# A change to a kernel

A Trainium2 kernel in Tile. Each change is traced through the code before it is run; then its result is given, and at the end why.

## The inputs

From the reference program:

~~~python
D_MODEL = 1024
BATCH = 1
SEQ = 2048
DEPTH = 2
GRID_W = 64
CTX_LEN = 256
N_MIXERS = 2
N_RWKV = (DEPTH + N_MIXERS - 1) // N_MIXERS
N_MLA = DEPTH // N_MIXERS
NORM_EPS = 1e-6
RWKV_HEAD = 64
RWKV_HEADS = D_MODEL // RWKV_HEAD
DECAY_LORA = 64
ICLR_LORA = 64
GN_EPS = 64e-5
N_DIR = 2
MLA_HEADS = 16
QK_NOPE = 64
QK_ROPE = 32
V_HEAD = 64
Q_LORA = 384
KV_LORA = 256
MLA_GATE = MLA_HEADS * V_HEAD
MLA_IN = Q_LORA + KV_LORA + QK_ROPE + MLA_GATE
ROPE_THETA = 10000.0
Q_BLOCK = 128
kernel_name = 'hybrid_rwkv7_mla_dit_prefix'
_drawn_inputs = setup_inputs
def setup_inputs(seed: int = 0) -> dict:
    key = jax.random.key(seed)
    ks = iter(jax.random.split(key, 40))
    nrm = lambda shape, scale: scale * jax.random.normal(next(ks), shape, jnp.float32)
    D, NR, NM = D_MODEL, N_RWKV, N_MLA
    return {
        'x': nrm((BATCH, SEQ, D), 1.0),
        'c': nrm((BATCH, D), 1.0),
        'ctx': nrm((BATCH, CTX_LEN, D), 1.0),
        'c_ctx': nrm((D,), 1.0),
        'norm_g': 1.0 + nrm((DEPTH, D), 0.05),
        'mod_w': nrm((DEPTH, D, 3 * D), 0.5 * D ** -0.5),
        'mod_b': nrm((DEPTH, 3 * D), 0.05),
        'rwkv_mu': jax.random.uniform(next(ks), (NR, 6, D), jnp.float32),
        'rwkv_w_in': nrm((NR, 4, D, D), D ** -0.5),
        'rwkv_w0': jax.random.uniform(next(ks), (NR, N_DIR, D), jnp.float32, -6.0, -1.0),
        'rwkv_w1': nrm((NR, N_DIR, D, DECAY_LORA), D ** -0.5),
        'rwkv_w2': nrm((NR, N_DIR, DECAY_LORA, D), 0.5 * DECAY_LORA ** -0.5),
        'rwkv_a0': nrm((NR, N_DIR, D), 0.1),
        'rwkv_a1': nrm((NR, N_DIR, D, ICLR_LORA), D ** -0.5),
        'rwkv_a2': nrm((NR, N_DIR, ICLR_LORA, D), 0.5 * ICLR_LORA ** -0.5),
        'rwkv_k_k': 0.85 + nrm((NR, D), 0.05),
        'rwkv_k_a': 1.0 + nrm((NR, D), 0.05),
        'rwkv_r_k': nrm((NR, RWKV_HEADS, RWKV_HEAD), 0.1),
        'rwkv_lnx_g': 1.0 + nrm((NR, D), 0.05),
        'rwkv_lnx_b': nrm((NR, D), 0.02),
        'rwkv_w_out': nrm((NR, D, D), D ** -0.5),
        'mla_w_in': nrm((NM, D, MLA_IN), D ** -0.5),
        'mla_q_norm_g': 1.0 + nrm((NM, Q_LORA), 0.05),
        'mla_w_qb': nrm((NM, Q_LORA, MLA_HEADS * (QK_NOPE + QK_ROPE)), Q_LORA ** -0.5),
        'mla_kv_norm_g': 1.0 + nrm((NM, KV_LORA), 0.05),
        'mla_w_kvb': nrm((NM, KV_LORA, MLA_HEADS * (QK_NOPE + V_HEAD)), KV_LORA ** -0.5),
        'mla_w_out': nrm((NM, MLA_GATE, D), MLA_GATE ** -0.5),
        'final_g': 1.0 + nrm((D,), 0.05),
    }
def setup_inputs(seed=0):
    import zlib
    import numpy as np
    out = dict(_drawn_inputs(seed))
    spreads = {}
    factors = {'ctx': 3.32,
     'c_ctx': 4.531,
     'norm_g': 3.912,
     'rwkv_w1': 8.0,
     'rwkv_w2': 8.0,
     'rwkv_a0': 8.0,
     'rwkv_k_k': 3.102,
     'rwkv_k_a': 3.37,
     'rwkv_lnx_g': 8.0,
     'rwkv_lnx_b': 8.0,
     'mla_q_norm_g': 8.0,
     'mla_w_qb': 4.229,
     'mla_kv_norm_g': 8.0}
    for name, (base, spread) in spreads.items():
        noise = np.random.default_rng([zlib.crc32(name.encode()), seed]).standard_normal(out[name].shape)
        drawn = base * np.exp(spread * noise) if base else spread * noise
        out[name] = __import__('jax').numpy.asarray(drawn.astype(out[name].dtype))
    for name, factor in factors.items():
        out[name] = (out[name] * factor).astype(out[name].dtype)
    return out
~~~

## The kernel

This version passes the check below. Parts that the changes do not touch are left out, as marked.

~~~python
import math
from contextlib import ExitStack
import numpy as np
import concourse.bass as bass
import concourse.bacc as _bacc
import concourse.tile as _tile
from concourse import mybir
from concourse.bass_utils import run_bass_kernel_spmd
F32 = mybir.dt.float32
F32R = mybir.dt.float32r
AF = mybir.ActivationFunctionType
ALU = mybir.AluOpType
PSUM = bass.MemoryType.PSUM
DRAM = bass.MemoryType.DRAM
P = 128
D = 1024
KT = 8
NCTX = 256
SEQ = 2048
T = NCTX + SEQ
NH = 16
HD = 64
C = 32
NCH = T // C
SB = 128
NSB = T // SB
CPS = SB // C
KAPPA = math.exp(-0.5)
BLOCKS = [(0, NCTX)] + [(NCTX + 512 * i, 512) for i in range(4)]
QL = 384
KVL = 256
QKD = 96
# ... lines 33 to 38 stand in the diff
    "mod_w": (2, D, 3 * D), "mod_b": (2, 3 * D), "rwkv_mu": (1, 6, D), "rwkv_w_in": (1, 4, D, D),
    "rwkv_w0": (1, 2, D), "rwkv_w1": (1, 2, D, 64), "rwkv_w2": (1, 2, 64, D), "rwkv_a0": (1, 2, D),
    "rwkv_a1": (1, 2, D, 64), "rwkv_a2": (1, 2, 64, D), "rwkv_k_k": (1, D), "rwkv_k_a": (1, D),
    "rwkv_r_k": (1, 16, 64), "rwkv_lnx_g": (1, D), "rwkv_lnx_b": (1, D), "rwkv_w_out": (1, D, D),
    "mla_w_in": (1, D, 1696), "mla_q_norm_g": (1, QL), "mla_w_qb": (1, QL, 1536),
    "mla_kv_norm_g": (1, KVL), "mla_w_kvb": (1, KVL, 2048), "mla_w_out": (1, D, D), "final_g": (D,),
}
def _consts():
    p = np.arange(128)
    ident = np.eye(128, dtype=np.float32)
    ind = np.zeros((128, 8, 32), np.float32)
    indt = np.zeros((128, 8, 128), np.float32)
    for f in range(8):
        ind[p, f, 2 * (f // 4) + p // 64] = 1.0
        indt[32 * (f % 4) + 2 * (f // 4) + p // 64, f, p] = 1.0
    smask = np.broadcast_to((np.arange(512) % C != 0).astype(np.float32), (128, 512))
    s = ((p % 64) % 32)[:, None]
    t = np.arange(32)[None, :]
    isk = (p % 64 < 32)[:, None]
    masks = []
    for d in range(2):
        ts, tr = (t, t) if d == 0 else (31 - t, 31 - t)
        sk = s if d == 0 else 31 - s
        ak = np.where(isk, (sk < t).astype(np.float32), 0.0)
        ar = np.where(isk, sk <= tr, s <= tr).astype(np.float32)
        masks.append(np.concatenate([ak, ar], 1).astype(np.float32))
    eye2 = (p[:, None] % 64 == np.arange(64)[None, :]).astype(np.float32)
    ones = np.ones((128, 128), np.float32)
    parts = {"ident": ident, "ind": ind.reshape(128, 256), "indt": indt.reshape(128, 1024), "smask": smask,
             "amask": np.concatenate(masks, 1), "eye2": eye2, "ones": ones}
    off, cols = {}, []
    n = 0
    for k, v in parts.items():
        off[k] = (n, v.shape[1])
        n += v.shape[1]
        cols.append(v.astype(np.float32))
    return np.ascontiguousarray(np.concatenate(cols, 1)), off
def _rope_tables():
    row = np.repeat(np.arange(SEQ // GRID_W), GRID_W).astype(np.float32)
    col = np.tile(np.arange(GRID_W), SEQ // GRID_W).astype(np.float32)
    inv = (1.0 / (np.float32(10000.0) ** (np.arange(0, 16, 2, dtype=np.float32) / np.float32(16)))).astype(np.float32)
    ang = np.concatenate([row[:, None] * inv, col[:, None] * inv], -1).astype(np.float32)
    cos, sin = np.cos(ang).astype(np.float32), np.sin(ang).astype(np.float32)
    ct = np.concatenate([cos, cos], 1).T
    st = np.concatenate([-sin, sin], 1).T
    return np.ascontiguousarray(np.concatenate([ct, st], 0))
_CONST, _COFF = _consts()
_ROPE = _rope_tables()
def rev(ap, n):
    return bass.AP(ap.tensor, ap.offset + n - 1, [ap.ap[0], [-1, n]])
def revlast(ap):
    step, n = ap.ap[-1]
    return bass.AP(ap.tensor, ap.offset + step * (n - 1), [list(x) for x in ap.ap[:-1]] + [[-step, n]])
def chunked(ap):
    return ap.rearrange("p (c t) -> p c t", t=C)
class Build:
    def __init__(self, nc, tc, ins, out):
        self.nc, self.tc, self.ins, self.out = nc, tc, ins, out
        self.dbg = {}
        self.gcol = {}
    def run(self, upto=99):
        nc, tc = self.nc, self.tc
        with ExitStack() as es:
            self.dp = es.enter_context(tc.tile_pool(name="dram", bufs=1, space=DRAM))
            self.cp = es.enter_context(tc.tile_pool(name="persist", bufs=1))
            self.scratch()
            self.params()
            if upto >= 1:
                self.mod(0)
                self.hidden()
            if upto >= 2:
                with ExitStack() as sv:
                    self.solve_pool(sv)
                    self.project()
                    if upto >= 3:
                        self.scan()
            if upto >= 5:
                self.mla_project()
            if upto >= 6:
                self.attention()
# ... lines 119 to 126 left out
    def scratch(self):
# ... lines 128 to 139 left out
        self.h2T = self.scr("h2T", [KT, P, T])
# ... lines 141 to 198 left out
    def mod_gen(self, l, sp, pp):
# ... lines 200 to 206 left out
        for kt in range(KT):
# ... lines 208 to 213 left out
            yield 5
# ... lines 215 to 259 left out
    def hidden(self):
        nc, ins = self.nc, self.ins
        with self.tc.tile_pool(name="hid_sb", bufs=2) as sp, self.tc.tile_pool(name="hid_ps", bufs=4, space=PSUM) as pp:
            for t0, W in BLOCKS:
                nt = W // P
                src = ins["ctx"][0] if t0 == 0 else ins["x"][0, t0 - NCTX:t0 - NCTX + W, :]
                vi = 1 if t0 == 0 else 0
# ... lines 267 to 285 left out
                nc.sync.dma_start(self.hT[:, :, t0:t0 + W].rearrange("k p t -> p k t"), ht[:, :, :W])
    def project(self):
# ... lines 288 to 291 left out
        with ExitStack() as es:
            bp = es.enter_context(tc.tile_pool(name="pr_big", bufs=1))
# ... lines 294 to 303 left out
            for t0, W in BLOCKS:
                self.project_block(t0, W, bp, wp, tp, pp, ind, indt, smask, w2d)
                if t0 == 0:
# ... lines 307 to 348 left out
    def project_block(self, t0, W, bp, wp, tp, pp, ind, indt, smask, w2d):
        nc, ins, col = self.nc, self.ins, self.col
        lo_edge, hi_edge = t0 in (0, NCTX), t0 + W in (NCTX, T)
        nch = W // C
        c0 = t0 // C
        hb = bp.tile([P, KT, 514], F32, name="hb")
        a, b = (1 if lo_edge else 0), (W + 1 if hi_edge else W + 2)
        nc.sync.dma_start(hb[:, :, a:b], self.hT[:, :, t0 - 1 + a:t0 - 1 + b].rearrange("k p t -> p k t"))
# ... lines 357 to 496 left out
        nc.sync.dma_start(self.bon[:, t0:t0 + W], bo[:, :W])
        lh, ll = lerp_split(2)
        for f in range(KT):
# ... lines 500 to 504 left out
            nc.sync.dma_start(self.vT[f, :, t0:t0 + W], vt[:, :W])
# ... lines 506 to 510 left out
            for e in range(2):
                nc.sync.dma_start(self.vtok[t0:t0 + W, e, f, :].rearrange("(n p) d -> p n d", p=P), vk[:, :W // P, e * 64:(e + 1) * 64])
        for k in range(KT):
            L = lerp(3, k)
            nc.sync.dma_start(self.L3[k, :, t0:t0 + W], L[:, :W])
    def wstream(self, fb, srcs, depth):
        it = iter(srcs)
        q = []
        for _ in range(depth):
            src = next(it, None)
            if src is not None:
                q.append(self.filler_w(fb, src))
        while q:
            yield q.pop(0)
            src = next(it, None)
# ... lines 526 to 537 left out
    def gate_filler(self, fb, pp):
# ... lines 539 to 541 left out
        for t0 in blocks:
            W = min(GB, T - t0)
            lh = fb.tile([P, KT, GB], F32R, name="f_h")
            ll = fb.tile([P, KT, GB], F32R, name="f_l")
            for k in range(KT):
                L = fb.tile([P, GB], F32, name="f_a", bufs=3)
                nc.sync.dma_start(L[:, :W], self.L3[k, :, t0:t0 + W])
                self.split(lh[:, k, :W], ll[:, k, :W], L[:, :W], nc.vector if k % 2 else nc.gpsimd)
            yield 2
            for f in range(KT):
                hi, lo = next(ws)
# ... lines 553 to 557 left out
                nc.sync.dma_start(self.G2[f, :, t0:t0 + W], th)
                yield W / 100
    def presplit_wout(self, fb):
        nc, ins = self.nc, self.ins
        self.wod = self.scrr("wod", [KT, P, 2, KT * P])
        for f in range(KT):
# ... lines 564 to 566 left out
            yield 5
    def wo_stream(self, fb, fs, depth):
# ... lines 569 to 571 left out
        for j in range(len(fs) + depth):
# ... lines 573 to 576 left out
            if j >= depth:
                w = q.pop(0)
                yield w[:, 0], w[:, 1]
    def ro_load(self, fb, b):
        nc = self.nc
        st = {"t0": b * FB}
# ... lines 583 to 601 left out
        nc.scalar.activation(vv, vv, AF.Sqrt, scale=1.0 / HD, bias=self.r_eps)
        nc.vector.reciprocal(vv, vv)
        st["yn"] = []
        for i in range(2):
            y, y1 = ys[i]
            vb = v[:, i, :].rearrange("p (c q) -> p c q", c=4).unsqueeze(3).to_broadcast([P, 4, 4, HD])
            nc.vector.tensor_tensor(y1.rearrange("p a b d -> p (a b d)").rearrange("p (q c d) -> p c q d", q=4, c=4), y, vb, ALU.mult)
            st["yn"].append(y1.rearrange("p a b d -> p (a b d)"))
        bo = fb.tile([P, FB], F32, name="r_sq")
        nc.sync.dma_start(bo, self.bon[:, b * FB:(b + 1) * FB])
        st["bh"] = fb.tile([P, FB], F32R, name="r_bh")
        st["bl"] = fb.tile([P, FB], F32R, name="r_bl")
        self.split(st["bh"], st["bl"], bo)
        return st
    def ro_feat(self, fb, pp, st):
        nc, col = self.nc, self.col
        t0, yn = st["t0"], st["yn"]
        oh = st["oh"] = fb.tile([P, KT, FB], F32R, name="f_h")
        ol = st["ol"] = fb.tile([P, KT, FB], F32R, name="f_l")
        for f in range(KT):
            vt = fb.tile([P, FB], F32, name="r_vt", bufs=3)
            nc.sync.dma_start(vt, self.vT[f, :, t0:t0 + FB])
            g = fb.tile([P, FB], F32, name="r_g", bufs=2)
            nc.sync.dma_start(g, self.G2[f, :, t0:t0 + FB])
            pt = pp.tile([P, 2, FB], F32, name="ps_g")
            for i in range(2):
                nc.tensor.matmul(pt[:, 0, i * P:(i + 1) * P], yn[i][:, f * P:(f + 1) * P], self.ident, is_transpose=True)
            nc.tensor.matmul(pt[:, 1, :], self.r_indt[:, f, :], st["bh"], start=True, stop=False)
            nc.tensor.matmul(pt[:, 1, :], self.r_indt[:, f, :], st["bl"], start=False, stop=True)
            nc.vector.tensor_tensor(vt, vt, pt[:, 1, :], ALU.mult)
            nc.vector.scalar_tensor_tensor(vt, pt[:, 0, :], col["lg"][:, f:f + 1], vt, ALU.mult, ALU.add)
            nc.vector.scalar_tensor_tensor(vt, vt, col["lb"][:, f:f + 1], g, ALU.add, ALU.mult)
            self.split(oh[:, f, :], ol[:, f, :], vt, nc.gpsimd)
            yield 1.0
    def ro_out(self, fb, pp, st, ws):
        nc, ins = self.nc, self.ins
        t0 = st["t0"]
        ctxb = t0 < NCTX
        vi = st["vi"] = 1 if ctxb else 0
        src = ins["ctx"][0] if ctxb else ins["x"][0, t0 - NCTX:t0 - NCTX + FB, :]
        xt = []
        for i in range(2):
            xi = fb.tile([P, D], F32, name="r_x", bufs=2)
            nc.sync.dma_start(xi, src[i * P:(i + 1) * P, :])
            xt.append(xi)
        x1 = st["x1"] = fb.tile([P, KT, FB], F32, name="r_x1")
        acc = st["acc"] = fb.tile([P, FB], F32, name="r_acc")
        yield 0
        for f in range(KT):
            hi, lo = next(ws)
            ps = pp.tile([P, 2, FB], F32, name="ps_g")
            for i in range(2):
                nc.tensor.matmul(ps[:, 1, i * P:(i + 1) * P], xt[i][:, f * P:(f + 1) * P], self.ident, is_transpose=True)
            self.mm3(ps[:, 0, :], hi, lo, st["oh"], st["ol"], FB)
            nc.scalar.copy(x1[:, f, :], ps[:, 1, :])
            nc.vector.scalar_tensor_tensor(x1[:, f, :], ps[:, 0, :], self.gcol[0][:, f, vi:vi + 1], x1[:, f, :], ALU.mult, ALU.add)
            if f == 0:
                nc.scalar.activation(acc, x1[:, f, :], AF.Square)
            else:
                sq = fb.tile([P, FB], F32, name="r_sq")
                nc.scalar.activation(sq, x1[:, f, :], AF.Square)
                nc.gpsimd.tensor_tensor(acc, acc, sq, ALU.add)
            yield 2.6
        if not ctxb:
            nc.sync.dma_start(self.x1T[:, :, t0 - NCTX:t0 - NCTX + FB].rearrange("k p t -> p k t"), x1)
    def ro_norm(self, fb, pp, st):
        nc = self.nc
        t0, vi, x1 = st["t0"], st["vi"], st["x1"]
        sst = pp.tile([P, 2, FB], F32, name="ps_g")
        for i in range(2):
            nc.tensor.matmul(sst[:, 0, i:i + 1], st["acc"][:, i * P:(i + 1) * P], self.ones_c[:, 0:1], start=True, stop=True)
        r = self.rstd(fb, sst[:, 0, 0:2], 2, 1.0 / D, 1e-6)
        dg = []
        for i in range(2):
            dg.append(fb.tile([P, P], F32, name=f"r_dg{i}"))
            nc.gpsimd.tensor_scalar(dg[i], self.ident, r[:, i:i + 1], None, ALU.mult)
        yield 0.2
        pr = pp.tile([P, 2, FB], F32, name="ps_g")
        for i in range(2):
            nc.tensor.matmul(pr[:, 0, i * P:(i + 1) * P], self.ones_c, dg[i], start=True, stop=True)
# ... lines 682 to 691 stand in the diff
        ws = self.wo_stream(fb, [f for _ in order for f in range(KT)], 2)
        prev = iter(())
# ... lines 694 to 711 stand in the diff
            prev = self.ro_norm(fb, pp, st)
        yield from prev
    @staticmethod
    def natb(d, n):
        return n if d == 0 else ((1 - n) if n < 2 else (19 - n))
    def solve_pool(self, es):
        self.svp = es.enter_context(self.tc.tile_pool(name="solve", bufs=1, side="right"))
        self.Nd = [self.scr(f"Nd{i}", [P, 32, 32]) for i in range(2)]
        self.TT = {}
    def solve(self, n):
        nc, sp, Nd = self.nc, self.svp, self.Nd
        JS = 10
        L = sp.tile([P, 32, 32], F32, name="Lt")
        for d in range(2):
            nc.sync.dma_start(L[d * 64:(d + 1) * 64].rearrange("p s t -> p (s t)"), self.Ld[d][self.natb(d, n)])
        Na = sp.tile([P, JS, 32], F32, name="Na")
        Nb = sp.tile([P, 32 - JS, 32], F32, name="Nb")
        nc.gpsimd.memset(Na, 0.0)
        nc.gpsimd.memset(bass.AP(Na.tensor, Na.offset, [Na.ap[0], [33, JS]]), 1.0)
        nc.gpsimd.memset(Nb, 0.0)
        nc.gpsimd.memset(bass.AP(Nb.tensor, Nb.offset + JS, [Nb.ap[0], [33, 32 - JS]]), 1.0)
        for s in range(31):
            for eng, N, j0, j1 in ((nc.vector, Na, 0, min(s + 1, JS)), (nc.gpsimd, Nb, JS, s + 1)):
                k = j1 - j0
                if k <= 0:
                    continue
                w = 31 - s
                tmp = sp.tile([P, 256 if j0 == 0 else 128], F32, name="tmpa" if j0 == 0 else "tmpb")
                tv = tmp[:, :k * w].rearrange("p (j t) -> p j t", t=w)
                eng.tensor_tensor(tv, N[:, 0:k, s:s + 1].to_broadcast([P, k, w]),
                                  L[:, s, s + 1:32].unsqueeze(1).to_broadcast([P, k, w]), ALU.mult)
                eng.tensor_tensor(N[:, 0:k, s + 1:32], N[:, 0:k, s + 1:32], tv, ALU.add)
            if s % 4 == 3:
                yield
        nc.sync.dma_start(Nd[n % 2][:, 0:JS, :], Na)
        nc.sync.dma_start(Nd[n % 2][:, JS:32, :], Nb)
        if n > 0:
            self.load_tt(n)
        yield
    def load_tt(self, n):
        nc = self.nc
        tt = self.ttp.tile([P, 2, 4, 4, 32], F32, name="tt", bufs=2)
        for d in range(2):
            for cls in range(4):
                l0 = d * 64 + cls * 16
                nc.sync.dma_start(tt[32 * cls:32 * cls + 32, d].rearrange("j q g t -> j (q g) t"),
                                  self.Nd[n % 2][l0:l0 + 16].rearrange("w j t -> j w t"))
        self.TT[n] = tt
    def scan(self):
        nc, ins, tc = self.nc, self.ins, self.tc
        JS = 10
        HP_CHAIN, HP_AA = 3000, 1500
        with ExitStack() as es:
            bp = es.enter_context(tc.tile_pool(name="sc_big", bufs=1))
            sp = es.enter_context(tc.tile_pool(name="sc_sb", bufs=2))
            pp = es.enter_context(tc.tile_pool(name="sc_ps", bufs=2, space=PSUM))
            es.enter_context(tc.manual_schedule(engines={mybir.EngineType.PE}))
            amask = bp.tile([P, 2, 64], F32, name="amask")
            o, n = _COFF["amask"]
            nc.sync.dma_start(amask.rearrange("p a b -> p (a b)"), ins["consts"][:, o:o + n])
            eye2 = bp.tile([P, 64], F32, name="eye2")
            o, n = _COFF["eye2"]
            nc.sync.dma_start(eye2, ins["consts"][:, o:o + n])
            BIG = [[bp.tile([P, NH, 2, 128], F32, name=f"big{d}{i}") for i in range(2)] for d in range(2)]
            for i in range(2):
                for d in range(2):
                    for e in range(2):
                        for cc in range(2):
                            eng = nc.vector if (i + cc) % 2 else nc.gpsimd
                            eng.tensor_copy(BIG[d][i][e * 64:(e + 1) * 64, e::2, 1, cc * 64:(cc + 1) * 64],
                                            eye2[e * 64:(e + 1) * 64, :].unsqueeze(1).to_broadcast([64, 8, 64]))
            SVU = [[bp.tile([P, 2, 8, 64], F32, name=f"svu{d}{i}") for i in range(2)] for d in range(2)]
            for d in range(2):
                for i in range(2):
                    nc.gpsimd.memset(SVU[d][i], 0.0)
            KBh = {}
            def nat(d, i):
                n, cc = i // CPS, i % CPS
                return self.natb(d, n) * CPS + (cc if d == 0 else 3 - cc)
            def big(d, i):
                return BIG[d][(i // 2) % 2], (nat(d, i) % 2) * 64
# ... lines 793 to 808 left out
            def aa(i):
                for d in range(2):
# ... lines 811 to 813 left out
                    for half in range(2):
# ... lines 815 to 826 left out
                        yield
            solve, TT = self.solve, self.TT
            def step(i, aag, fillin):
# ... lines 830 to 838 left out
                    for h in range(NH):
                        r = slice(32 * (h % 4), 32 * (h % 4) + 32)
                        nc.tensor.matmul(xp[r, h // 4, :], B[:, h, 0, k:k + 32], S[:, h % 2, h // 2, :], start=True, stop=True)
                    X[d] = sp.tile([P, 4, 64], F32, name="xs")
                    nc.scalar.copy(X[d], xp)
                def u_of(d):
                    (B, k), S = BK[d], SV[d]
                    up = pp.tile([P, 4, 64], F32, name="ps_xu", bufs=2)
                    for h in range(NH):
                        cls, q = h % 4, h // 4
                        r = slice(32 * cls, 32 * cls + 32)
                        nc.tensor.matmul(up[r, q, :], tt[r, d, q, cs[d] % 4, :], X[d][r, q, :], start=True, stop=True)
                    for cls in range(4):
                        e = cls % 2
                        ur = slice(96, 128) if e == 0 else slice(32, 64)
                        dst = S[ur, e, cls // 2:8:2, :]
                        if cls < 2:
                            nc.vector.tensor_copy(dst, up[32 * cls:32 * cls + 32, :, :])
                        else:
                            nc.scalar.copy(dst, up[32 * cls:32 * cls + 32, :, :])
                def s_of(d):
                    (B, k), S, c = BK[d], SV[d], cs[d]
                    nx = SVU[d][(i + 1) % 2]
                    ps = pp.tile([P, 8, 64], F32, name="ps_s", bufs=1)
                    for h in range(NH):
                        e = h % 2
                        nc.tensor.matmul(ps[e * 64:(e + 1) * 64, h // 2, :], B[:, h, 1, k:k + 64], S[:, e, h // 2, :], start=True, stop=True)
                    for e in range(2):
                        r = slice(e * 64, (e + 1) * 64)
                        nc.vector.tensor_tensor(nx[r, e, :, :], ps[r, :, :], self.EC[d][r, :, c:c + 1].to_broadcast([64, 8, 64]), ALU.mult)
                def y_of(d):
                    (B, k), S, c = BK[d], SV[d], cs[d]
                    yp = pp.tile([P, 4, 64], F32, name="ps_xu", bufs=2)
                    for h in range(NH):
                        cls, q = h % 4, h // 4
                        nc.tensor.matmul(yp[32 * cls:32 * cls + 32, q, :], B[:, h, 0, k + 32:k + 64], S[:, h % 2, h // 2, :], start=True, stop=True)
                    ys = sp.tile([P, 4, 64], F32, name="ys")
                    nc.scalar.copy(ys, yp)
                    nc.sync.dma_start(self.yd[d][c // 8][c % 8].rearrange("k t x -> (k t) x"), ys.rearrange("p q d -> p (q d)"))
                    if i + 2 < NCH:
                        load_v(d, i + 2)
                def hp(fn, d):
                    with tc.high_priority(HP_CHAIN):
                        fn(d)
                hp(x_of, 0)
                hp(x_of, 1)
                hp(u_of, 0)
                next(aag, None)
                hp(u_of, 1)
                rate = self.fill_rate[0 if i < 47 else 1] / 3
                fillin(rate)
                if not last:
                    hp(s_of, 0)
                next(aag, None)
                hp(y_of, 0)
                fillin(rate)
                if not last:
                    hp(s_of, 1)
                next(aag, None)
                hp(y_of, 1)
                fillin(rate)
            def run_all(g):
                for _ in g:
                    pass
            def filler():
                with tc.tile_pool(name="sc_m", bufs=1, side="right") as fb:
                    yield from self.mod_gen(1, fb, pp)
                with tc.tile_pool(name="sc_f", bufs=1, side="right") as fb:
                    yield from self.gate_filler(fb, pp)
                    yield from self.presplit_wout(fb)
                with tc.tile_pool(name="sc_r", bufs=1, side="right") as fb:
                    self.ones_c = fb.tile([P, P], F32, name="ones_c")
                    nc.vector.memset(self.ones_c, 1.0)
                    self.r_eps = fb.tile([P, 1], F32, name="r_eps")
                    nc.vector.memset(self.r_eps, 64e-5)
                    self.r_indt = self.load_indt(fb, fb, "f_w", bufs=3)
                    order = ((0, 8), (4, 47), (5, 47), (3, 55), (6, 55), (2, 63), (7, 63), (1, 71), (8, 71))
                    yield from self.readout_filler(fb, pp, order)
            self.credit = 0.0
            fill = filler()
# ... lines 919 to 925 stand in the diff
                for i in range(2):
                    load_v(d, i)
            load_half(0)
            run_all(aa(0))
            run_all(aa(1))
            load_half(1)
            sol = None
            for i in range(NCH):
                n, cc = i // CPS, i % CPS
                self.now = i
                aag = aa(i + 2) if i + 2 < NCH else iter(())
                step(i, aag, fillin)
                if i % 2 == 1 and i // 2 + 2 < NCH // 2:
                    load_half(i // 2 + 2)
                if cc == 0 and n + 1 < NSB:
                    sol = solve(n + 1)
                if sol is not None:
                    for _ in range(3):
                        next(sol, None)
                    if cc == 3:
                        run_all(sol)
                        sol = None
                run_all(aag)
            self.now = 99
            run_all(fill)
    fill_rate = (5.4, 10.5)
    def load_wres(self, pool, src, kt, n, name, stage):
        nc = self.nc
        hi = pool.tile([P, kt, n], F32R, name=name + "_hi")
        lo = pool.tile([P, kt, n], F32R, name=name + "_lo")
        for k in range(kt):
            for m in range(0, n, 1024):
                w = min(1024, n - m)
                raw = stage.tile([P, 1024], F32, name="wstage")
                nc.sync.dma_start(raw[:, :w], src[k * P:(k + 1) * P, m:m + w])
                nc.scalar.copy(hi[:, k, m:m + w], raw[:, :w])
                nc.gpsimd.tensor_tensor(lo[:, k, m:m + w], raw[:, :w], hi[:, k, m:m + w].bitcast(F32), ALU.subtract)
        return hi, lo
    def gate_rows(self, pool, l, i, name):
        nc = self.nc
        g = pool.tile([P, D], F32, name=name)
        nc.sync.dma_start(g, self.gates[l][i:i + 1, :].to_broadcast([P, D]))
        nc.vector.tensor_scalar(g, g, 0.5, None, ALU.mult)
        return g
    def split(self, hi, lo, src, eng=None):
        nc = self.nc
        nc.scalar.copy(hi, src)
        (eng or nc.vector).tensor_tensor(lo, src, hi.bitcast(F32), ALU.subtract)
    def out_tile(self, pp, oh, ol, wh, wl, i, n):
        nc = self.nc
        ps = pp.tile([P, 512], F32, name="ps_o")
        for k in range(KT):
            a, b = oh[:, k, i * P:(i + 1) * P], ol[:, k, i * P:(i + 1) * P]
            x, y = wh[:, k, n * 512:(n + 1) * 512], wl[:, k, n * 512:(n + 1) * 512]
            nc.tensor.matmul(ps, a, x, start=k == 0, stop=False)
            nc.tensor.matmul(ps, a, y, start=False, stop=False)
            nc.tensor.matmul(ps, b, x, start=False, stop=k == KT - 1)
        return ps
    def mla_project(self):
        nc, ins, tc, col = self.nc, self.ins, self.tc, self.col
        self.qT = self.scr("qT", [NH, QKD, SEQ])
        self.kT = self.scr("kTd", [NH, 64, T])
        self.kpe = self.scr("kpe", [32, T])
        self.V = self.scr("V", [T, D])
        self.mG = self.scr("mG", [KT, P, SEQ])
        with ExitStack() as es:
            bp = es.enter_context(tc.tile_pool(name="ml_big", bufs=1))
            wp = es.enter_context(tc.tile_pool(name="ml_w", bufs=2))
            tp = es.enter_context(tc.tile_pool(name="ml_t", bufs=2))
            pp = es.enter_context(tc.tile_pool(name="ml_ps", bufs=3, space=PSUM))
            ones = bp.tile([P, P], F32, name="m_ones")
            o, n = _COFF["ones"]
            nc.sync.dma_start(ones, ins["consts"][:, o:o + n])
            rope = bp.tile([P, SEQ], F32, name="m_rope")
            for i in range(2):
                nc.sync.dma_start(rope[i * 64:(i + 1) * 64, :], ins["rope"])
            wqh = bp.tile([P, 3, NH, P], F32R, name="wq_hi")
            wql = bp.tile([P, 3, NH, P], F32R, name="wq_lo")
            wq = ins["mla_w_qb"][0].rearrange("(k p) (h m) -> k p h m", p=P, m=QKD)
            for k in range(3):
# ... lines 1006 to 1022 left out
            for t0, W in BLOCKS:
                ctxb = t0 == 0
                lh = bp.tile([P, KT, 512], F32R, name="hh")
                ll = bp.tile([P, KT, 512], F32R, name="hl")
                for k in range(KT):
                    hf = tp.tile([P, 512], F32, name="hf")
                    nc.sync.dma_start(hf[:, :W], self.h2T[k, :, t0:t0 + W])
# ... lines 1030 to 1068 left out
                else:
                    xs = slice(t0 - NCTX, t0 - NCTX + W)
# ... lines 1071 to 1074 left out
                nc.sync.dma_start(self.kpe[:, t0:t0 + W], kp[0:32, :W])
                if not ctxb:
                    xs = slice(t0 - NCTX, t0 - NCTX + W)
# ... lines 1078 to 1087 left out
                for p in range(8):
# ... lines 1089 to 1092 left out
                    nc.sync.dma_start(self.kT[2 * p:2 * p + 2, :, t0:t0 + W].rearrange("h d t -> (h d) t"), kt[:, :W])
                for i in range(W // P):
                    for n in range(2):
# ... lines 1096 to 1104 left out
                        nc.sync.dma_start(self.V[t0 + i * P:t0 + (i + 1) * P, n * 512:(n + 1) * 512], vt)
# ... lines 1106 to 1115 left out
    def attention(self):
# ... lines 1117 to 1121 left out
        with ExitStack() as es:
            bp = es.enter_context(tc.tile_pool(name="at_k", bufs=2))
# ... lines 1124 to 1147 left out
            def prepass(p, g, kk):
                res = []
                for h2 in range(2):
# ... lines 1151 to 1158 left out
                    for t in range(4):
                        mx = tp.tile([P, 8], F32, name="mx", bufs=4)
                        for j, (k0, kw) in enumerate(KBS):
# ... lines 1162 to 1164 left out
                            yield
# ... lines 1166 to 1172 left out
            def main(p, g, kk, v, qq, bg):
# ... lines 1174 to 1181 left out
                for kt in range(NK):
                    for h2 in range(2):
# ... lines 1184 to 1196 left out
                        next(bg, None)
# ... lines 1198 to 1204 left out
                    next(bg, None)
# ... lines 1206 to 1235 left out
    def finish(self):
        nc, ins, tc = self.nc, self.ins, self.tc
        with ExitStack() as es:
            bp = es.enter_context(tc.tile_pool(name="fi_big", bufs=1))
# ... lines 1240 to 1245 left out
            for b in range(4):
# ... lines 1247 to 1254 left out
                x1 = bp.tile([P, KT, 512], F32, name="fx1")
                nc.sync.dma_start(x1, self.x1T[:, :, q0:q0 + 512].rearrange("k p t -> p k t"))
                ss = tp.tile([P, 8], F32, name="fss")
                for i in range(4):
                    for n in range(2):
# ... lines 1260 to 1264 left out
                        for f in range(4):
                            nc.tensor.matmul(px[:, f * P:(f + 1) * P], x1[:, n * 4 + f, i * P:(i + 1) * P], self.ident, is_transpose=True)
# ... lines 1267 to 1288 left out
~~~

## The check

Each version is built for the chip and then run in the instruction-level simulator with its race detector on. The run must end, and the outputs must be finite and agree with the reference within bounds. A version can fail by a data race, a semaphore race, a deadlock, NaN or inf, wrong values, a read of memory that it has not written, or a refusal by the build. The simulator fills memory that was never written with NaN and refuses most reads of bytes that still belong to an earlier tile. Tile gives a tile its slot at its first write; tiles of one tag take their slots in the order in which the code first writes them, while other ready work may be reordered; a deadlock over slots is found when the kernel is built. The race detector takes semaphore waits and drains, with what follows from them, as order. Queue order serves between TensorE's matmuls and transposes, except in the row-tile case below; on another engine it does not order a compute instruction's write after an earlier compute instruction's read, whatever the distance. It also counts as data races, when nothing orders them, two engines on one PSUM bank and 32-partition quadrant, reads included; two matmuls from different row tiles of one tiling mode into one bank and quadrant; and two Pool instructions in which different Q7 cores both read or both write the same 16 partitions, the cores being counted from each operand's start partition. A wait on an engine's compute instruction covers its earlier compute instructions. Most reads of SBUF or PSUM bytes last written under another tensor's name are refused, padding included.

## Change 1, to the kernel above

~~~diff
--- before.py
+++ after.py
@@ -33,6 +33,7 @@
 GRID_W = 64
 SCALE = 1.0 / math.sqrt(QKD)
 FB = 256
+BREAK = 1000
 GB = 512
 _SHAPES = {
     "x": (1, SEQ, D), "c": (1, D), "ctx": (1, NCTX, D), "c_ctx": (D,), "norm_g": (2, D),
@@ -682,10 +683,10 @@
         rb = fb.tile([P, FB], F32, name="r_acc")
         nc.scalar.copy(rb, pr[:, 0, :])
         for f in range(KT):
-            h = fb.tile([P, FB], F32, name="r_vt", bufs=3)
-            (nc.gpsimd if f % 2 else nc.vector).tensor_tensor(h, x1[:, f, :], rb, ALU.mult)
+            h = x1[:, f, :]
+            (nc.gpsimd if f % 2 else nc.vector).tensor_tensor(h, h, rb, ALU.mult)
             nc.scalar.activation(h, h, AF.Identity, scale=self.A1[:, f, vi:vi + 1], bias=self.B1[:, f, vi:vi + 1])
-            nc.sync.dma_start(self.h2T[f, :, t0:t0 + FB], h)
+        nc.sync.dma_start(self.h2T[:, :, t0:t0 + FB].rearrange("k p t -> p k t"), x1)
         yield 0.6
     def readout_filler(self, fb, pp, order):
         ins = self.ins
@@ -694,18 +695,18 @@
         nxt = None
         for j, (b, at) in enumerate(order):
             while self.now < at:
-                yield next(prev, 99)
+                yield next(prev, BREAK)
             st = nxt
             if st is None:
                 st = self.ro_load(fb, b)
-                yield 99
+                yield BREAK
             nxt = None
             yield next(prev, 0)
             for f, c in enumerate(self.ro_feat(fb, pp, st)):
                 yield c
                 if f == 3:
                     yield next(prev, 0)
-            yield 99
+            yield BREAK
             if j + 1 < len(order) and self.now >= order[j + 1][1]:
                 nxt = self.ro_load(fb, order[j + 1][0])
             yield from self.ro_out(fb, pp, st, ws)
@@ -919,7 +920,8 @@
             def fillin(rate):
                 self.credit = min(self.credit + rate, rate)
                 while self.credit > 0:
-                    self.credit -= next(fill, 99)
+                    c = next(fill, BREAK)
+                    self.credit = 0.0 if c == BREAK else self.credit - c
             self.ttp = sp
             self.load_tt(0)
             for d in range(2):
~~~

### Trace

1. The hunks, in order.
   - Constant: `BREAK = 1000`.
   - `ro_norm`: `h` is now `x1[:, f, :]`, written in place, no longer a tile of tag `r_vt`. Eight DMAs to `h2T` become one from the whole of `x1`.
   - `readout_filler`: three yields of 99 become `BREAK`.
   - `fillin`: a `BREAK` sets `self.credit` to 0.0, where 99 used to be subtracted.

2. Does the in-place norm spoil the residual? In `ro_out`, the DMA to `self.x1T` is emitted after its loop, and `yield from self.ro_out` completes before `prev = self.ro_norm(...)`. The writes to `x1` therefore follow that DMA in traced order, and the tile's access history makes them wait for its read. `acc` was computed earlier from the unmodified values. Nothing after `ro_norm` reads x1 for another purpose. This closes.

3. Is the new operand legal? `x1` is [128, 8, 256] F32 in SBUF. `tensor_tensor` has output equal to its first input, with the same address and step, so each element is read before its own write. `rb` is SBUF, so GpSimd touches no PSUM. The activation in place is elementwise too, on another engine, and the tile dependency orders it.

4. Shape of the combined DMA: `h2T` is `[KT, P, T]`. The slice rearranged to "p k t" is [128, 8, 256], equal to `x1`. On the SBUF side dim 0 is the partition, as the Trainium skill's DMA page requires. The nine blocks of `order` cover t0 = 0..2048, so all 2304 columns are written.

5. Can tag `r_x1`, with one slot, deadlock? The next block's `x1` is first written in `ro_out`. Before it, `yield next(prev, 0)` runs the norm to `yield 0.2`, and the one at `f == 3` runs it to `yield 0.6`, which includes the DMA. All old accesses are traced before the new first write. `r_vt` only loses users. This closes.

6. Does `fillin` end? An exhausted `fill` returns `BREAK`, credit becomes 0.0 and the loop stops. Zero-cost yields are finite in number. Termination is safe.

7. What did 99 do besides ending a call? Subtracted from credit, it stopped all filler for 99/3.5, about 28 calls at the later rate. A wait for `at` was therefore polled rarely. Now it is polled in every call. Are the `at` values safe under that?

8. Position of calls in `step(i)`: two `fillin(rate)` calls come before `hp(y_of, 1)`, one after it. `self.now = i` is set before `step`. A gate equal to the last producing step is satisfied in the first call, before that step's `y_of`.

9. Producers by block, with `yd[d][c // 8][c % 8]`:
   - Block 0: chunks 0..7, last step 7, gate 8: safe.
   - Block 4: direction 1 has natb = 19 - n, so n = 10, 11 give superblocks 9, 8; the last step is 47, gate 47.
   - Blocks 3 and 6: last step 55, gate 55. Blocks 2 and 7: last 63, gate 63.
   - Block 1: superblocks 3, 2 come from n = 16, 17, so last step 71, gate 71. At i = 71, c = 2*4 + (3-3) = 8, which is `yd[1][1][0]`.

   Only the third call of such a step is late enough.

10. When does the filler reach the gates? Printed costs: `mod_gen` 8 × 5 = 40; `gate_filler` over T in 512s 4 × (2 + 40.96) + 22.48 = 194.32; `presplit_wout` 40. The total is 274.32. The `blocks` line and parts of `mod_gen` are left out, so this sum rests on the printed yields. Steps 0..46 grant 47 × 5.4 = 253.8; the remaining 20.52 takes six calls of 3.5. `ro_load(0)` falls in the third call of step 48.

11. First block by hand.
    - Step 49, call 1: 3.5 pays four feats, leaving -0.5. Call 2: 3.0 pays three. Call 3 pays the last feat, then `BREAK`.
    - Step 50: `ro_out` starts. Its eight yields of 2.6 over six calls end in the third call of step 51, with 0.2 left.
    - Blocks 4 and 5 take steps 52..54 and 55..57; their norm costs 0.2 and 0.6 fit the same calls.
    - Prefetch of block 4 occurs at step 50, of 5 at 53, of 3 at 56: each late enough.

12. Middle blocks: block 3 takes 58..60, block 6 takes 61..63. The prefetch check for block 2 at step 62 fails against 63. Block 6 ends in the third call of step 63, so `ro_load(2)` is emitted after `hp(y_of, 1)` of step 63, which is just late enough. Block 2 takes 64..66, block 7 takes 67..69.

13. Last gate: the check for block 1 at step 68 fails. After block 7 ends at 69, the wait loop finishes the norm in step 70 and yields `BREAK` per call. In step 71, call 1, `self.now < at` is 71 < 71, false, so `ro_load(1)` is emitted. `y_of(1)` for i = 71, which writes `yd[1][1][0]`, is emitted afterwards. The exact load lines are left out, but `ys` normalised inside `ro_load` can come only from the scan's result.

14. What does the dependency tracking do? It sees a read and then a write, so it orders the write after the read. No race results: the read gets 32 tokens of a DRAM scratch area that no instruction has yet written. Never-written memory is NaN in the simulator. The old pacing put this block into `run_all(fill)`, after the scan.

15. Forecast: the in-place norm and wide DMA should hold; the likely fault is the gate at 71, opened two calls early. It depends on unseen yields adding less than about four calls of cost. Met first would be NaN in the data loaded for block 1, with an unwritten-memory report as the neighbouring form. A race or deadlock is not indicated.

Verdict before the run: it produces NaN or inf (chance of passing: 31 in 100).

### Result

The version produced NaN or inf.

~~~text
NonfiniteError: yd1_1_80 has 32768 nan elements, 100%
~~~

## Trying a fix

Steps 13 and 14 found this fault: yd1_1_80 fits yd[1][1], whose chunk 8 direction 1 writes only after two fillin calls of step 71. The 32768 elements equal one chunk, 4 x 32 x 256. Every gate equal to its block's last producing step needs one more.

~~~diff
--- before.py
+++ after.py
@@ -914,5 +914,5 @@
                     nc.vector.memset(self.r_eps, 64e-5)
                     self.r_indt = self.load_indt(fb, fb, "f_w", bufs=3)
-                    order = ((0, 8), (4, 47), (5, 47), (3, 55), (6, 55), (2, 63), (7, 63), (1, 71), (8, 71))
+                    order = ((0, 8), (4, 48), (5, 48), (3, 56), (6, 56), (2, 64), (7, 64), (1, 72), (8, 72))
                     yield from self.readout_filler(fb, pp, order)
             self.credit = 0.0
~~~

No gate now opens before both directions have written the block. Gate 72 stays closed through step 71, then self.now = 99 lets run_all(fill) load blocks 1 and 8. Waiting only advances the finished block's norm, so the single slots of r_x1 and r_acc keep their order. The remaining risk is a fault in the in-place norm or the wide DMA that the early NaN hid; traced dependencies make that unlikely. Chance of passing: 88 in 100.

The patched version passed the check.

The run confirms that the later gates remove the NaN and that the in-place norm and the wide DMA pass with them; nothing was run on a chip. The patch cures the fault. "Every gate equal to its block's last producing step needs one more" says too much: by the trace's count, step 71 alone was entered too early. The other raised gates guard against other pacings and give up loads in a late call, as block 2's in step 63.

## Why change 1 failed

The deciding rule is Tile's: a dependency follows traced order, so a load traced ahead of its producer is ordered before the write instead of waiting for it. Before the change, each 99 blocked about 28 calls at the later rate, and block 1 was left to `run_all(fill)`. A chip would be harmed as well: by the code it would read scratch bytes before their producer.

The trace in hindsight. The forecast was right. Step 13 decided it, with steps 8 and 9 giving the late write of chunk 8; steps 8 and 13 hold, and so does step 9 for block 1. Step 9's last sentence is too broad: the last write of blocks 5 to 8 is direction 0's, in `hp(y_of, 0)`, so for them the second call of the producing step is late enough too. Step 10 rested on the unprinted `blocks` line and parts of `mod_gen`; step 13 rested on the unprinted loads in `ro_load`. The failing run settles that a block 1 tile of direction 1 was loaded unwritten, though not the exact call, and settles step 15's doubt between a NaN and an unwritten-memory report. The patched version bears out steps 2 to 6 on the in-place norm, the wide DMA and termination.

To carry over. When a change to pacing lets interleaved filler run sooner, compare each step gate with where inside that step the last producer is traced. A gate equal to the producing step is too early if the filler passes it in a call before that write.
